# A change to a kernel

A Trainium2 kernel in Tile for eight cores. Each change is traced through the code before it is run; then its result is given, and at the end why.

## The inputs

From the reference program:

~~~python
D_MODEL = 2048
BATCH = 1
SEQ = 256
DEPTH = 1
DEEPNORM_ALPHA = (2.0 * DEPTH) ** 0.25
DEEPNORM_BETA = (8.0 * DEPTH) ** -0.25
LN_EPS = 1e-5
RMS_EPS = 1e-6
ROPE_THETA = 10000.0
NEG_INF = -1e30
Q_BLOCK = 128
D_FF = 5632
FFN_RES_WEIGHT = 0.5
MLA_HEADS = 8
MLA_Q_RANK = 512
MLA_KV_RANK = 256
MLA_NOPE_DIM = 128
MLA_ROPE_DIM = 64
MLA_V_DIM = 128
NSA_HEADS = 8
NSA_KV_HEADS = 2
NSA_HEAD_DIM = 128
NSA_GROUP = NSA_HEADS // NSA_KV_HEADS
CMP_BLOCK = 32
CMP_STRIDE = 16
CMP_HIDDEN = 256
SEL_BLOCK = 64
SEL_TOPK = 16
WINDOW = 512
N_BRANCH = 3
FORCE_BONUS = 1e4
MIX_WIDTH = MLA_HEADS * MLA_V_DIM + NSA_HEADS * NSA_HEAD_DIM
NSA_KV_WIDTH = NSA_KV_HEADS * NSA_HEAD_DIM
IN_SIZES = (MLA_Q_RANK, MLA_KV_RANK, MLA_ROPE_DIM, NSA_HEADS * NSA_HEAD_DIM,
            NSA_KV_WIDTH, NSA_KV_WIDTH, NSA_KV_WIDTH, NSA_KV_WIDTH, NSA_KV_WIDTH, NSA_KV_WIDTH,
            N_BRANCH * NSA_HEADS)
IN_COLS = sum(IN_SIZES)
kernel_name = "hybrid_mla_nsa_macaron_deepnorm"
~~~

The reference program's inputs, by name, type and shape, before any split over the cores:

~~~text
x: bfloat16 [1, 256, 2048]
ffn1_w_gate: bfloat16 [1, 2048, 5632]
ffn1_w_up: bfloat16 [1, 2048, 5632]
ffn1_w_down: bfloat16 [1, 5632, 2048]
ln1_g: bfloat16 [1, 2048]
ln1_b: bfloat16 [1, 2048]
w_in: bfloat16 [1, 2048, 3416]
mla_q_norm_g: bfloat16 [1, 512]
mla_w_uq: bfloat16 [1, 512, 1536]
mla_kv_norm_g: bfloat16 [1, 256]
mla_w_ukv: bfloat16 [1, 256, 2048]
nsa_gate_b: bfloat16 [1, 24]
nsa_cmp_pe_k: bfloat16 [1, 32, 128]
nsa_cmp_w1_k: bfloat16 [1, 4096, 256]
nsa_cmp_w2_k: bfloat16 [1, 256, 128]
nsa_cmp_pe_v: bfloat16 [1, 32, 128]
nsa_cmp_w1_v: bfloat16 [1, 4096, 256]
nsa_cmp_w2_v: bfloat16 [1, 256, 128]
w_out: bfloat16 [1, 2048, 2048]
ln2_g: bfloat16 [1, 2048]
ln2_b: bfloat16 [1, 2048]
ffn2_w_gate: bfloat16 [1, 2048, 5632]
ffn2_w_up: bfloat16 [1, 2048, 5632]
ffn2_w_down: bfloat16 [1, 5632, 2048]
ln3_g: bfloat16 [1, 2048]
ln3_b: bfloat16 [1, 2048]
~~~

## The kernel

This version passes the check below. Parts that the changes do not touch are left out, as marked.

~~~python
import contextlib
import ml_dtypes
import numpy as np
from concourse import mybir, bass
import concourse.tile as tile
AX = ("core_a", "core_b", "hbm")
BF = mybir.dt.bfloat16
F32 = mybir.dt.float32
AF = mybir.ActivationFunctionType
OP = mybir.AluOpType
AXX = mybir.AxisListType.X
ALL = [list(range(8))]
ALPHA = 2.0 ** 0.25
NEG = -1e30
def input_shard_spec():
    col = (None, None, AX)
    return {
        "ffn1_w_gate": col, "ffn1_w_up": col, "ffn1_w_down": (None, AX, None),
        "ffn2_w_gate": col, "ffn2_w_up": col, "ffn2_w_down": col,
        "mla_w_uq": col, "mla_w_ukv": col, "w_out": col,
        "ln3_g": (None, AX), "ln3_b": (None, AX),
    }
# ... lines 23 to 25 left out
    def cs(d):
        half = d // 2
        inv = np.float32(10000.0) ** (-np.arange(half, dtype=np.float32) * np.float32(2.0 / d))
        ang = inv[:, None] * pos[None, :]
        c, sn = np.cos(ang), np.sin(ang)
        return np.concatenate([c, c], 0), np.concatenate([sn, -sn], 0)
# ... lines 32 to 53 left out
def kernel(tc, ins, outs):
    nc = tc.nc
    pe, act, dve, pool, sp = nc.tensor, nc.scalar, nc.vector, nc.gpsimd, nc.sync
    SYNC = mybir.DependencyInfo(mybir.DependencyClass.Sync, mybir.DependencyReason.DATA)
# ... lines 58 to 61 left out
    def load(dst, src, after=None, eng=None):
        d = (eng or sp).dma_start(out=dst, in_=src)
        if after is not None:
            tc.add_manual_dep(d.ins, after.ins.name, SYNC, reason="pace the load")
        return d
    with tc.sbuf_pool(name="sb", bufs=1) as sb, tc.psum_pool(name="ps", bufs=1) as pp, \
            tc.sbuf_pool(name="wk", bufs=1) as wk:
        def T(shape, dt=BF, name=None, tag=None, bufs=1):
            return sb.tile(shape, dt, name=name, tag=tag or name, bufs=bufs)
        def W(shape, dt=BF, name=None, tag=None, bufs=2):
            return wk.tile(shape, dt, name=name, tag=tag or name, bufs=bufs)
        def PS(shape=(128, 512), dt=F32, tag="acc", bufs=6):
            return pp.tile(list(shape), dt, name=tag, tag=tag, bufs=bufs)
        def PM(shape=(128, 512), dt=F32):
            return PS(shape, dt, "mis", 2)
        xT = T([128, 16, 256], name="xT", tag="xT8")
        hgA = T([128, 8, 768], name="hgA")
        hgB = T([128, 8, 640], name="hgB")
        zg = T([128, 8, 2, 256], name="zg")
        sg1 = T([128, 9, 4], F32, name="sg1")
        sg2 = T([128, 9, 4], F32, name="sg2")
# ... lines 83 to 87 left out
        cG = T([128, 8, 60], name="cG")
        yG = hgB[:].rearrange("p r f -> p (r f)")[:, 0:4096].rearrange("p (j r f) -> p j r f", j=2, r=8)
        oG = yG
        og = zg
        xv = ins["x"][0]
        def gu_views(pre):
            return (ins[pre + "_w_gate"][0].rearrange("(k p) f -> p k f", p=128),
                    ins[pre + "_w_up"][0].rearrange("(k p) f -> p k f", p=128))
        def alloc_ffn(n):
            return dict(
                wA=T([128, 16, 2, 384], name="wA" + n, tag="wA"),
                wB=T([128, 16, 2, 320], name="wB" + n, tag="wB"),
                dD=T([128, 5, 2048], name="dD" + n, tag="dD"),
                dC=T([128, 8, 256], name="dC" + n, tag="dC"),
                wC=T([128, 16, 2, 64], name="wC" + n, tag="wC"))
# ... lines 103 to 106 left out
        def load_x(a, b, after=None):
            d = sp.dma_start(out=xT[:, a:b, :], in_=xv[:, 128 * a:128 * b], transpose=True)
            if after is not None:
                tc.add_manual_dep(d.ins, after.ins.name, SYNC, reason="pace the load")
        def load_B(f, gv, uv, k0, k1, after=None, eng=None):
            load(f["wB"][:, k0:k1, 0, :], gv[:, k0:k1, 384:704], after, eng)
            return load(f["wB"][:, k0:k1, 1, :], uv[:, k0:k1, 384:704], after, eng)
        def load_A(f, gv, uv, k0, k1, after=None, eng=None):
            load(f["wA"][:, k0:k1, 0, :], gv[:, k0:k1, 0:384], after, eng)
            return load(f["wA"][:, k0:k1, 1, :], uv[:, k0:k1, 0:384], after, eng)
        for a, b in ((0, 2), (2, 4)):
            load_x(a, b)
        load_A(f1, g1v, u1v, 0, 1, eng=act)
        load_A(f1, g1v, u1v, 1, 2, eng=act)
        for k in range(2, 8, 2):
            load_A(f1, g1v, u1v, k, k + 2, eng=act)
            load_B(f1, g1v, u1v, k - 2, k, eng=act)
        load_B(f1, g1v, u1v, 6, 8, eng=act)
        load_A(f1, g1v, u1v, 8, 10, eng=act)
        misc = T([128, 316], name="misc")
        rope = T([128, 4, 256], name="rope")
        sel = T([128, 3], name="sel")
        vecs = T([128, 128], name="vecs")
        pes = T([64, 128], name="pes")
        pp_id = pool.partition_id()
        gateb = T([128, 3], name="gateb")
        ln3g = T([128, 256], name="ln3g")
        ln3b = T([128, 256], name="ln3b")
        ident = misc[:, 0:128]
        causal = misc[:, 128:256]
        cadd = misc[:, 256:286].rearrange("p (t k) -> p t k", t=2)
        cmul = misc[:, 286:316].rearrange("p (t k) -> p t k", t=2)
        cos128, sin128 = rope[:, 0, :], rope[:, 1, :]
        cos64, sin64 = rope[0:64, 2, :], rope[0:64, 3, :]
        ones = T([128, 128], name="ones")
        dve.memset(ones[:], 1.0)
        wz = T([128, 256], name="wz")
        dve.memset(wz[:], 0.0)
        ones_d = T([128, 1], name="ones_d")
        dve.memset(ones_d[:], 1.0 / 2048)
        mhalf = T([128, 4], F32, name="mhalf")
        dve.memset(mhalf[:], -0.5)
        for t_, e_ in ((sg1, 1e-5), (sg2, 1e-5)):
            dve.memset(t_[:, 8, :], 0.0)
            dve.memset(t_[:, 8, 1:4:2], e_)
        dve.memset(sg3[:, :, 8, :], 0.0)
        dve.memset(sg3[:, :, 8, 2:3], 2048 * 4e-5)
        kc = T([128, 264], name="kc")
        dve.memset(kc[:, 256:264], 0.0)
        pv = dve.partition_id()
        recv = [hgA, hgB, zg, sg1, sg2, sg3, rG, cG]
        NS = 32
        pA = T([128, 16, 128], name="pA", tag="w4")
        pP = T([128, 16, 256], name="pP", tag="w8")
        pQ = T([128, 16, 128], name="pQ")
        wv = ins["w_in"][0].rearrange("(k p) f -> p k f", p=128)
        sid = sp.partition_id()
        a_col = sp.snap(sid * 128 + ((sid + 1) // 8) * 2392)
        p_col = sp.snap(1856 + (sid % 6) * 256)
        q_col = sp.snap(832 + sid * 128)
        l0 = sp.snap((sid % 4) * 1024)
        f2 = None
        g2v, u2v = gu_views("ffn2")
        JORD = [2 * r + j for j in range(2) for r in range(8)]
        ALLT = slice(0, 256)
        NSC = 128.0 ** -0.5
        with contextlib.ExitStack() as stack:
            stack.enter_context(tc.manual_schedule())
            def gather(dst, src, pat="R p f -> S p R f"):
                s = sems.pop(0)
                n = cc.remote_dma_broadcast_einops(dst, src, remote_sem=s, repeat=pat)
                cc.wait_inc(s, n, acquire=[dst])
            def a2a(dst, src, pat="R p S f -> S p R f"):
                s = sems.pop(0)
                n = cc.remote_dma_broadcast_einops(dst, src, remote_sem=s, rearrange=pat)
                cc.wait_inc(s, n, acquire=[dst])
            def preload(func):
                d = W([128, 1], F32, name="pre")
                act.activation(d[:], mhalf[:, 0:1], func)
            def warm(n, wt=None, start=True):
                if wt is None:
                    wt = PM()[:, 0:256]
                for _ in range(n):
                    r = pe.matmul(wt, lhsT=ones[:], rhs=wz[:], start=start, stop=True, skip_group_check=True)
                return r
            def small_products(ps, col, w, gb, k):
                pe.matmul(ps[:, 2 * col:2 * col + 2], lhsT=w, rhs=gb[:, k, :], start=(col == 0 and k == 0), stop=(k == 15),
                          skip_group_check=True)
            def up_A(p1, wA, k, rhs, first, last):
                for i in range(3):
                    for s in range(2):
                        r = pe.matmul(p1[i][:, 256 * s:256 * s + 256], lhsT=wA[:, k, s, 128 * i:128 * i + 128],
                                  rhs=rhs, start=(first and s == 0), stop=(last and s == 1), skip_group_check=True)
                return r
            def up_B(p2, wB, k, rhs, first, last):
                for i in range(2):
                    for s in range(2):
                        pe.matmul(p2[i][:, 256 * s:256 * s + 256], lhsT=wB[:, k, s, 128 * i:128 * i + 128],
                                  rhs=rhs, start=(first and s == 0), stop=(last and s == 1), skip_group_check=True)
            def up_C(p, wC, k, rhs, first, last):
                pe.matmul(p[:, 0:256], lhsT=wC[:, k].rearrange("p s f -> p (s f)"), rhs=rhs, start=first, stop=last)
            def copy_C(f):
                for c in range(4):
                    act.copy(f["wC"][:, 4 * c:4 * c + 4], f["wB"][:, 4 * c:4 * c + 4, :, 256:320])
            def glu(dst, gp, up, w=128):
                sg = W([128, 256], name="sg")
                act.activation(sg[0:w], gp, AF.Silu)
                for d, s in dst:
                    r = dve.tensor_tensor(d, up[:, s], sg[0:w, s], OP.mult)
                return r
            hA = T([128, 3, 256], name="hA1", tag="hA")
            hB = T([128, 2, 256], name="hB1", tag="hB")
            h5 = T([128, 256], name="h5")
            p1 = [PS() for _ in range(3)]
            warm(11)
            p2 = [PS() for _ in range(3)]
            def copy_C1(k):
                dve.tensor_copy(f1["wC"][:, k:k + 2], f1["wB"][:, k:k + 2, :, 256:320])
            def up_C1(k):
                up_C(p2[2], f1["wC"], k, xT[:, k, :], k == 0, k == 15)
            def up_A1(k):
                return up_A(p1, f1["wA"], k, xT[:, k, :], k == 0, k == 15)
            def up_B1(k):
                copy_C1(k)
                for kk in (k, k + 1):
                    up_B(p2, f1["wB"], kk, xT[:, kk, :], kk == 0, kk == 15)
# ... lines 233 to 261 left out
            for i in range(3):
                hA1 = glu([(hA[:, i, :], ALLT)], p1[i][:, 0:256], p1[i][:, 256:512])
            load(misc[:], misc_d[:, :], up5, pool)
            for n, nm in enumerate(("ln1_g", "ln1_b", "ln2_g", "ln2_b")):
# ... lines 266 to 269 left out
            load(pes[32:64, :], ins["nsa_cmp_pe_v"][0], up5, pool)
            cc = stack.enter_context(tc.collective(replica_groups=ALL, shared_outs=[t[:] for t in recv], sems=NS))
            sems = list(cc.sems)
            for k in range(8, 16, 2):
                act.copy(f1["wC"][:, k:k + 2], f1["wB"][:, k:k + 2, :, 256:320])
            for k in range(8, 16):
                up_B(p2, f1["wB"], k, xT[:, k, :], False, k == 15)
            for i in range(2):
                hB1 = glu([(hB[:, i, :], ALLT)], p2[i][:, 0:256], p2[i][:, 256:512])
            for k in range(8, 16):
                up_C1(k)
            glu([(h5[64 * u:64 * u + 64], ALLT) for u in range(2)], p2[2][0:64, 0:256], p2[2][64:128, 0:256], 64)
            preload(AF.Exp)
            ident32 = T([128, 128], F32, name="ident32")
# ... lines 284 to 299 left out
            own = T([128, 4, 2], F32, name="own")
            dve.tensor_copy(own[:], vq[:, :, bass.ds(2 * pv, 2)])
            gA = T([128, 1], F32, name="gA")
            gcol = dve.snap(pv + 64)
            dve.tensor_copy(gA[:], vT[:, bass.ds(gcol, 1)])
            aown = T([128, 4, 2], F32, name="aown")
            dve.tensor_scalar(aown[:], own[:], ALPHA, None, OP.mult)
            bown = T([128, 4, 2], F32, name="bown")
            dve.tensor_scalar(bown[:], own[:], 2 * ALPHA, None, OP.mult)
            xa1 = T([128, 2, 256], F32, name="xa1", tag="xa")
            dve.tensor_scalar(xa1[:], xT[:, bass.ds(2 * pv, 2), :], ALPHA, None, OP.mult)
            def pre_gain(xa, n, eng=dve):
                xg = T([128, 2, 256], F32, name="xg%d" % n, tag="xg")
                for j in range(2):
                    eng.tensor_scalar(xg[:, j, :], xa[:, j, :], own[:, 2 * n, j:j + 1], None, OP.mult)
                return xg
            xg1 = pre_gain(xa1, 0)
            hg1 = T([128, 2], F32, name="hg1")
            dve.tensor_scalar(hg1[:], own[:, 0, :], 0.5, None, OP.mult)
            load(pP[:], wv[:, :, bass.ds(p_col, 256)])
            wuq = T([128, 4, 192], name="wuq")
            wukv = T([128, 2, 256], name="wukv")
            w2 = T([128, 2, 2, 128], name="w2")
            def load_Q(a, b, after=None):
                return load(pQ[:, 4 * a:4 * b, :], wv[:, 4 * a:4 * b, bass.ds(q_col, 128)], after)
            load(sel[:], sel_d[:, :].rearrange("p (c b) -> p c b", b=3)[:, bass.ds(sid, 1), :])
            load(gateb[:], ins["nsa_gate_b"][0].rearrange("(b h) -> b h", h=8)[:, bass.ds(sid, 1)]
                 .rearrange("b h -> (b h)").partition_broadcast(128))
            load(wukv[:], ins["mla_w_ukv"][0].rearrange("(k p) f -> p k f", p=128))
            load_Q(0, 1)
            ys = T([128, 2, 8, 256], name="ys", tag="x8")
            def down1(bk, S, j, i, **flags):
                w = f1["dD"][:, i, 256 * S + 128 * j:256 * S + 128 * j + 128]
                pe.matmul(bk[S // 2][:, 256 * (S % 2):256 * (S % 2) + 256], lhsT=w, rhs=hA[:, i, :] if i < 3 else hB[:, i - 3, :],
                          skip_group_check=True, **flags)
            def down1_half(bk, j, first):
                for g in range(2):
                    for v in range(2):
                        for u in range(2):
                            pe.matmul(bk[2 * g + u][:, 256 * v:256 * v + 256],
                                      lhsT=f1["dC"][64 * u:64 * u + 64, 2 * g + v, 128 * j:128 * j + 128],
                                      rhs=h5[64 * u:64 * u + 64, :], start=(first and v == 0), stop=False, skip_group_check=True)
            def put(bk, S, j, ts=slice(0, 256)):
                if S % 2:
                    pv_ = bk[S // 2][:].rearrange("p (s f) -> p s f", s=2)
                    f = act.copy if S % 4 == 3 else dve.tensor_copy
                    return f(ys[:, j, S - 1:S + 1, ts], pv_[:, :, ts])
            def total(j, y, ts=slice(0, 256)):
                for r in range(8):
                    pe.matmul(y[:, ts], lhsT=ident, rhs=yG[:, j, r, ts], start=(r == 0 and ts.start == 0), stop=(r == 7),
                              skip_group_check=True)
            zq_i = []
            def send_z(y, j, ts, coef, xa, xg, cg, z, zs, zq=None):
                zi = dve.scalar_tensor_tensor(zs[:, j, ts], y[:, ts], cg[:, j:j + 1], xg[:, j, ts], OP.mult, OP.add)
                gather(zg[:, :, j, ts], zs[:, j, ts])
                dve.scalar_tensor_tensor(z[:, j, ts], y[:, ts], coef, xa[:, j, ts], OP.mult, OP.add)
                if zq is None:
                    zq = W([128, 2, 256], name="zq", tag="f1k", bufs=6)
                act.activation(zq[:, 1, ts], z[:, j, ts], AF.Square)
                zq_i.append(act.copy(zq[:, 0, ts], z[:, j, ts]))
                return zi, zq
            def add_stats(j, zq, stp):
                for s in (1, 0):
                    for t in range(2):
                        r = pe.matmul(stp[:, 2 * t + s:2 * t + s + 1], lhsT=zq[:, s, 128 * t:128 * t + 128], rhs=ones_d[:],
                                  start=(j == 0 and s == 1 and t == 0), stop=(j == 1), skip_group_check=True)
                return r
            TH = (slice(0, 128), slice(128, 256))
            bk = [PS() for _ in range(4)]
            for S in range(8):
                for i in range(3):
                    down1(bk, S, 0, i, start=(S % 2 == 0 and i == 0), stop=False)
            down1_half(bk, 0, False)
            for S in range(8):
                for i in range(3, 5):
                    down1(bk, S, 0, i, start=False, stop=(i == 4 and S % 2 == 1))
                pi = put(bk, S, 0)
            a2a(yG[:, 0], ys[:, 0])
            for c in range(0, 16, 8):
                load(pA[:, c:c + 8, :], wv[:, c:c + 8, bass.ds(a_col, 128)], pi)
            bk = [PS() for _ in range(4)]
            down1_half(bk, 1, True)
            z1 = T([128, 2, 256], F32, name="z1", tag="z")
            zs1 = T([128, 2, 256], name="zs1", tag="zs")
            y0 = PS()
            for ts in TH:
                for S in range(8):
                    for i in range(5):
                        w = f1["dD"][:, i, 256 * S + 128:256 * S + 256]
                        pe.matmul(bk[S // 2][:, 256 * (S % 2) + ts.start:256 * (S % 2) + ts.stop], lhsT=w,
                                  rhs=hA[:, i, ts] if i < 3 else hB[:, i - 3, ts], start=False, stop=(i == 4 and S % 2 == 1),
                                  skip_group_check=True)
                    pi = put(bk, S, 1, ts)
                a2a(yG[:, 1, :, ts], ys[:, 1, :, ts])
                if ts.start == 0:
                    total(0, y0)
                    zi, zq0 = send_z(y0, 0, ALLT, 0.5, xa1, xg1, hg1, z1, zs1)
            def send_stats(stp, sg_):
                st = W([128, 4], F32, name="st")
                sti = dve.tensor_copy(st[:], stp[:, 0:4])
                gather(sg_[:, 0:8], st[:])
                return sti
            def stats(sg_):
                tot = W([128, 2, 2], F32, name="tot")
                dve.tensor_reduce(tot[:].rearrange("p a b -> p (a b)"), sg_.rearrange("p r f -> p f r"), AXX, OP.add)
                var = W([128, 2], F32, name="var")
                for t in range(2):
                    dve.scalar_tensor_tensor(var[:, t:t + 1], tot[:, t, 0:1], tot[:, t, 0:1], tot[:, t, 1:2], OP.mult, OP.subtract)
                dve.tensor_scalar(var[:], var[:], -1.0, 1e-5, OP.mult, OP.max)
                rstd = W([128, 2], F32, name="rstd")
                pool.tensor_tensor(rstd[:], var[:], mhalf[:, 0:2], OP.pow)
                return tot, var, rstd
            def spread(cols, dst):
                bp = PM()
                for t in range(2):
                    pe.matmul(bp[:, 128 * t:128 * t + 128], lhsT=cols[t].to_broadcast([128, 128]), rhs=ident32[:],
                              start=(t == 0), stop=(t == 1), skip_group_check=True)
                if dst is not None:
                    act.copy(dst[:], bp[:, 0:256])
                return bp[:, 0:256]
            def token_rows(sg_, n):
                tot, var, rstd = stats(sg_[:])
                rm = W([128, 2, 2], F32, name="rm")
                dve.tensor_copy(rm[:, 0], rstd[:])
                dve.tensor_tensor(rm[:, 1], tot[:, :, 0], rstd[:], OP.mult)
                hl = W([128, 2, 4], name="hl")
                rmf = rm[:].rearrange("p c t -> p (c t)")
                dve.tensor_copy(hl[:, 0], rmf)
                dve.tensor_tensor(hl[:, 1], rmf, hl[:, 0], OP.subtract)
                rb = T([128, 256], F32, name="rb%d" % n, tag="rb")
                mrb = T([128, 256], F32, name="mrb%d" % n, tag="mrb")
                bp = PM()
                for c in range(2):
                    for t in range(2):
                        for h in range(2):
                            pe.matmul(bp[:, 256 * c + 128 * t:256 * c + 128 * t + 128],
                                      lhsT=hl[:, h, 2 * c + t:2 * c + t + 1].to_broadcast([128, 128]), rhs=ident,
                                      start=(c == t == h == 0), stop=(h == 1), skip_group_check=True)
                act.copy(rb[:], bp[:, 0:256])
                act.copy(mrb[:], bp[:, 256:512])
                return rb, mrb
            def own_x(z, rb, mrb, g, b, out, eng=dve, js=(0, 1)):
                for j in js:
                    t = W([128, 256], F32, name="tg", tag="f1k", bufs=6)
                    eng.tensor_tensor(t[:], z[:, j, :], rb[:], OP.mult)
                    eng.tensor_tensor(t[:], t[:], mrb[:], OP.subtract)
                    eng.tensor_scalar(out[:, j, :], t[:], g[:, j:j + 1], b[:, j:j + 1], OP.mult, OP.add)
            wps = PM()
            tiles = [pP[:, :, 0:128], pP[:, :, 128:256], pA[:], pQ[:]]
            def smalls(cs, a=0, b=16):
                for c in cs:
                    for k in range(a, b):
                        small_products(wps, c, tiles[c][:, k, :], gb[0], k)
            def shift_rows(wpv, n):
                nwx = W([128, 3, 6], name="nwx")[:, 0:n]
                dve.tensor_scalar(nwx[:, :, 0:2], wpv[:, :, 0:1].to_broadcast([128, n, 2]), -1.0, None, OP.mult)
                dve.tensor_copy(nwx[:, :, 3:5], wpv[:, :, 1:2].to_broadcast([128, n, 2]))
                dve.scalar_tensor_tensor(nwx[:, :, 2], wpv[:, :, 0], -1.0, nwx[:, :, 0], OP.mult, OP.subtract)
                dve.tensor_tensor(nwx[:, :, 5], wpv[:, :, 1], nwx[:, :, 3], OP.subtract)
                pt = PS([128, n, 128], BF)
                for c in range(n):
                    pe.transpose(pt[0:6, c, :], nwx[:, c, :], ident)
                nwT = W([6, 3, 128], name="nwT")[:, 0:n]
                act.copy(nwT, pt[0:6])
                return nwT
            pb = PS()
            pa = PS()
            pq = PS()
            outp = [pb[:, 0:256], pb[:, 256:512], pa[:, 0:256], pq[:, 0:256]]
            def proj(cs, j, a=0, b=8):
                for k in JORD[8 * j + a:8 * j + b]:
                    for c in cs:
                        pe.matmul(outp[c], lhsT=tiles[c][:, k, :], rhs=zg[:, k // 2, k % 2, :], start=(k == 0 and c != 1),
                                  stop=False, skip_group_check=True)
            def proj_k(c, ks_):
                for k in ks_:
                    pe.matmul(outp[c], lhsT=tiles[c][:, k, :], rhs=zg[:, k // 2, k % 2, :], start=(k == 0), stop=False,
                              skip_group_check=True)
            smalls((0, 1))
            y1 = PS()
            total(1, y1, TH[0])
            zi, zq1 = send_z(y1, 1, TH[0], 0.5, xa1, xg1, hg1, z1, zs1)
            for c in range(0, 4, 2):
                r = 128 - 32 * c
                load(rope[0:r, c:c + 2], rope_d[0:r, :].rearrange("p (a f) -> p a f", a=4)[:, c:c + 2], zi)
            proj((0, 1), 0, 0, 3)
            total(1, y1, TH[1])
            zi, _ = send_z(y1, 1, TH[1], 0.5, xa1, xg1, hg1, z1, zs1, zq1)
            proj((0, 1), 0, 3, 7)
            stp = PM()
            add_stats(0, zq0, stp)
            add_stats(1, zq1, stp)
            sti = send_stats(stp, sg1)
            proj((0, 1), 0, 7, 8)
            smalls((2,))
            w1 = T([128, 2, 8, 256], name="w1", tag="xT8")
            for i, nm in ((1, "nsa_cmp_w1_v"), (0, "nsa_cmp_w1_k")):
                load(w1[:, i], ins[nm][0][bass.ds(l0, 1024), :].rearrange("(l p) f -> p l f", p=128), zq_i[-1])
            load_Q(1, 4, zq_i[-1])
            proj((0, 1), 1, 0, 3)
            nw012 = shift_rows(wps[:, 0:6].rearrange("p (c b) -> p c b", b=2), 3)
            proj((0, 1), 1, 3, 7)
            tot, var, rstd = stats(sg1[:])
            tk = W([128, 2, 6], name="tk", bufs=1)
            dve.tensor_copy(tk[:, :, 0:3:2], tot[:, :, 0:1].to_broadcast([128, 2, 2]))
            dve.tensor_tensor(tk[:, :, 1:2], tot[:, :, 0:1], tk[:, :, 0:1], OP.subtract)
            rb = T([128, 256], F32, name="rb1", tag="rb")
            std = W([128, 2, 1], F32, name="std", bufs=1)
            dve.tensor_tensor(std[:, :, 0], var[:], rstd[:], OP.mult)
            dve.tensor_copy(tk[:, :, 3:6:2], std[:].to_broadcast([128, 2, 2]))
            dve.tensor_tensor(tk[:, :, 4:5], std[:], tk[:, :, 3:4], OP.subtract)
            spread([rstd[:, t:t + 1] for t in range(2)], rb)
            ptk = PS([128, 2, 128], BF)
            for t in range(2):
                pe.transpose(ptk[0:6, t, :], tk[:, t, :], ident)
            tkT = W([6, 256], name="tkT", bufs=1)
            dve.tensor_copy(tkT[:], ptk[0:6].rearrange("p t f -> p (t f)"))
            def shift(c):
                pe.matmul(outp[c], lhsT=(nw012[:, c] if c < 3 else nw3_[:, 0]), rhs=tkT[:], start=False, stop=True, skip_group_check=True)
            proj((0, 1), 1, 7, 8)
            shift(0)
            shift(1)
            proj((2,), 0)
            proj((2,), 1)
            shift(2)
            kvS = T([128, 2, 4, 256], name="kvS")
            for i in range(2):
                dve.tensor_tensor(kvS[:, i, 0, :], outp[i], rb[:], OP.mult)
                if i == 0:
                    act.copy(kvS[:, i, 1:4, :], kvS[:, i, 0, :].unsqueeze(1).to_broadcast([128, 3, 256]))
                else:
                    kvi = dve.tensor_copy(kvS[:, i, 1:4, :], kvS[:, i, 0, :].unsqueeze(1).to_broadcast([128, 3, 256]))
            a2a(kvG, kvS[:].rearrange("p a b f -> p (a b) f"))
            mr = W([128, 2], F32, name="mrs")
            dve.tensor_tensor(mr[:], tot[:, :, 0], rstd[:], OP.mult)
            mrb = T([128, 256], F32, name="mrb1", tag="mrb")
            aS = T([128, 2, 256], name="aS")
            ca = W([128, 256], F32, name="ca", tag="f1k", bufs=6)
            dve.tensor_tensor(ca[:], outp[2], rb[:], OP.mult)
            hi = act.activation(aS[:, 0, :], ca[:], AF.Identity, scale=gA[:])
            gather(aG[:, 0], aS[:, 0, :])
            sqA = W([128, 256], name="sqA")
            act.activation(sqA[:], ca[:], AF.Square)
            lo = dve.scalar_tensor_tensor(aS[:, 1, :], ca[:], gA[:], aS[:, 0, :], OP.mult, OP.subtract)
            smalls((3,), 0, 8)
            proj_k(3, range(0, 8))
            rp = PM()
# ... lines 547 to 550 left out
            rSi = dve.tensor_copy(rS[:], rp[:, 0:2])
            gather(rG[:], rS[:])
            load(wuq[:], ins["mla_w_uq"][0].rearrange("(k p) f -> p k f", p=128), kvi)
            gather(aG[:, 1], aS[:, 1, :])
            smalls((3,), 8, 16)
            proj_k(3, range(8, 16))
            nw3_ = shift_rows(wps[:, 6:8].rearrange("p (c b) -> p c b", b=2), 1)
            qs = T([128, 256], name="qs")
            def rope_steps(dst, src, co, si, d, eng):
                h = d // 2
                n = "p" if eng is pool else "d"
                t1 = W([128, 256], name="rt1" + n)[0:d]
                t2 = W([128, 256], name="rt2" + n)[0:d]
                yield eng.tensor_tensor(t1, src, co, OP.mult)
                yield eng.tensor_tensor(t2[0:h, :], src[h:d], si[h:d], OP.mult)
                yield eng.tensor_tensor(t2[h:d, :], src[0:h], si[0:h], OP.mult)
                yield eng.tensor_tensor(dst, t1, t2, OP.add)
            def rope_T(dst, src, co, si, d, eng=dve):
                return list(rope_steps(dst, src, co, si, d, eng))[-1]
# ... lines 570 to 572 left out
            f2 = alloc_ffn("2")
            def load_A2(c0, c1, after, halves=(0, 1)):
                for c in range(c0, c1):
                    kk = slice(JORD[2 * c], JORD[2 * c + 1] + 1, 2)
                    for s in halves:
                        load(f2["wA"][:, kk, s, :], (g2v, u2v)[s][:, kk, 0:384], after)
            ka = T([128, 2, 8, 15], name="ka")
            lq = dve.snap((pv % 4) * 8)
            lq1 = dve.snap((pv % 4) * 8 + 256)
            kvf = kvG.rearrange("p r f -> p (r f)")
            def window(i, win):
                wv3 = win.rearrange("p (i s) -> p s i", s=16)[:, 0:8, :]
                return dve.tensor_tensor(ka[:, i], wv3, peT[:, i, bass.ds(lq, 8)].unsqueeze(2).to_broadcast([128, 8, 15]), OP.add)
            class Branch:
                def __init__(self, bank):
                    self.bank = bank
                def scores(self, pairs):
                    sc = self.bank
                    pe.matmul(sc[:, 0:128], lhsT=ident, rhs=causal, start=True, stop=False, skip_group_check=True)
                    pe.matmul(sc[:, 256:384], lhsT=ident, rhs=causal, start=False, stop=False, skip_group_check=True)
                    for n, (a, b) in enumerate(pairs):
                        lst = n == len(pairs) - 1
                        pe.matmul(sc[:, 0:128], lhsT=a[:, 0:128], rhs=b[:, 0:128], start=False, stop=False, skip_group_check=True)
                        pe.matmul(sc[:, 128:384], lhsT=a[:, 128:256], rhs=b, start=False, stop=lst, skip_group_check=True)
                    self.reg = [sc[:, 0:128], sc[:, 128:384]]
                def maxima(self, scale):
                    mx = W([128, 2], F32, name="mx", bufs=4)
                    for t in range(2):
                        dve.tensor_reduce(mx[:, t:t + 1], self.reg[t], AXX, OP.max, negate=True)
                    if scale is not None:
                        dve.tensor_tensor(mx[:], mx[:], scale[:], OP.mult)
                    self.p = W([128, 384], name="p", bufs=3)
                    self.sm = W([128, 2], F32, name="sm", bufs=4)
                    self.preg = [self.p[:, 0:128], self.p[:, 128:384]]
                    for t in range(2):
                        act.activation(self.preg[t], self.reg[t], AF.Exp, bias=mx[:, t:t + 1],
                                       scale=1.0 if scale is None else scale[:, t:t + 1], accum_out=self.sm[:, t:t + 1])
                def normal(self, gate, eng):
                    rc = W([128, 2], F32, name="rc", bufs=4)
                    dve.reciprocal(rc[:], self.sm[:])
                    for t in range(2):
                        if gate is None:
                            eng.tensor_scalar(self.preg[t], self.preg[t], rc[:, t:t + 1], None, OP.mult)
                        else:
                            eng.tensor_scalar(self.preg[t], self.preg[t], rc[:, t:t + 1], gate[:, t:t + 1], OP.mult, OP.mult)
                def turn(self, bank):
                    self.tp = bank([128, 3, 128], BF)
                    for n in range(3):
                        pe.transpose(self.tp[:, n, :], self.p[:, 128 * n:128 * n + 128], ident)
                def fetch(self, eng):
                    self.pT = W([128, 3, 128], name="pT", bufs=3)
                    (act.copy if eng is act else eng.tensor_copy)(self.pT[:], self.tp[:])
                def values(self, v, oT, ofirst, olast):
                    pT = self.pT
                    pe.matmul(oT[:, 0:256], lhsT=v[0], rhs=pT[:, 0:2, :], start=ofirst, stop=False, skip_group_check=True)
                    pe.matmul(oT[:, 128:256], lhsT=v[1], rhs=pT[:, 2, :], start=False, stop=olast, skip_group_check=True)
            vt = T([128, 2, 2, 128], name="vt")
            ks = T([128, 2, 256], name="ks")
            oS = T([128, 2, 256], name="oS")
            qn_p, on, om, sc_n, sc_w, sc_m = (PS() for _ in range(6))
            kn_p = om[:, 256:512]
            qv_p = qn_p
            Bs, Bw, Bm = Branch(sc_n), Branch(sc_w), Branch(sc_m)
            cps = PM()
            def hidden(i, first):
                for h in range(2):
                    for l in range(8):
                        pe.matmul(cps[:, 30 * i + 15 * h:30 * i + 15 * h + 15], lhsT=w1[:, i, l, 128 * h:128 * h + 128],
                                  rhs=ka[:, i, l, :], start=first, stop=(l == 7), skip_group_check=True)
                        first = False
            def mla_q(h):
                for k in range(4):
                    pe.matmul(qn_p[:, 0:256], lhsT=wuq[:, k, 0:128], rhs=aG[:, h, k, :], start=(h == 0 and k == 0), stop=(h == 1 and k == 3), skip_group_check=True)
            def mla_k(h):
                for k in range(2):
                    pe.matmul(kn_p, lhsT=wukv[:, k, 0:128], rhs=aG[:, h, 4 + k, :], start=(h == 0 and k == 0), stop=(h == 1 and k == 1),
                              skip_group_check=True)
            window(1, kvf[:, bass.ds(lq1, 240)])
            rope_T(ks[:, 1, :], kvG[:, 4, :], cos128, sin128, 128, pool)
            hidden(1, True)
            shift(3)
            warm(3, sc_n[:, 0:256])
            rope_T(kc[:, 0:256], kvG[:, 0, :], cos128, sin128, 128)
            window(0, kc[:, bass.ds(lq, 240)])
            hidden(0, False)
            cS = T([128, 60], name="cS")
            csi = act.copy(cS[:], cps[:, 0:60])
            vp = PM([128, 2, 2, 128], BF)
            for i, r in enumerate((3, 5)):
                for t in range(2):
                    pe.transpose(vp[:, i, t, :], kvG[:, r, 128 * t:128 * t + 128], ident)
            act.copy(vt[:], vp[:])
            dve.scalar_tensor_tensor(qs[:], outp[3], NSC, rb[:], OP.mult, OP.mult)
            rq = rope_steps(qT[:], qs[:], cos128, sin128, 128, dve)
            next(rq), next(rq)
            ms = W([128, 4], F32, name="ms")
            dve.tensor_reduce(ms[:, 0:2], rG[:, 4:6, :].rearrange("p r f -> p f r"), AXX, OP.add)
            dve.tensor_reduce(ms[:, 2:4], rG[:, 0:4, :].rearrange("p r f -> p f r"), AXX, OP.add)
            dve.tensor_scalar(ms[:, 0:2], ms[:, 0:2], 1.0 / 256, 1e-6, OP.mult, OP.add)
            dve.tensor_scalar(ms[:, 2:4], ms[:, 2:4], 1.0 / 512, 1e-6, OP.mult, OP.add)
            gather(cG[:], cS[:])
            for i, nm in enumerate(("nsa_cmp_w2_k", "nsa_cmp_w2_v")):
                load(w2[:, i], ins[nm][0].rearrange("(k p) f -> p k f", p=128), csi)
# ... lines 676 to 693 left out
            xa2 = T([128, 2, 256], F32, name="xa2", tag="xa")
            own_x(z1, rb, mrb, aown[:, 0, :], aown[:, 1, :], xa2, pool, (0,))
            Bw.scores([(qT[:], ks[:, 1, :])])
            for k in range(4):
                pe.matmul(om[0:64, 0:256], lhsT=wuq[:, k, 128:192], rhs=aG[:, 0, k, :], start=False, stop=(k == 3), skip_group_check=True)
            gl = W([128, 2, 3], F32, name="gl")
            dve.tensor_tensor(gl[:], gp[:, 0:6].rearrange("p (t b) -> p t b", t=2), gateb[:].unsqueeze(1).to_broadcast([128, 2, 3]), OP.add)
            gt = T([128, 2, 3], F32, name="gt")
            act.activation(gt[:], gl[:], AF.Tanh, scale=0.5)
            qr0 = T([64, 256], name="qr0")
            act.copy(qr0[:], om[0:64, 0:256])
            Bs.scores([(qT[:], ks[:, 0, :])])
            mla_q(0)
            mla_k(1)
            hk = dve.snap((pv // 4) * 4)
            hx = W([128, 60], F32, name="hx")
            dve.tensor_reduce(hx[:], cG[:, bass.ds(hk, 4), :].rearrange("p r f -> p f r"), AXX, OP.add)
            hu = W([128, 60], F32, name="hu")
            dve.tensor_tensor(hu[:], hx[:], hx[:], OP.mult)
            dve.tensor_scalar(gt[:], gt[:], 0.5, 0.5, OP.mult, OP.add)
            dve.tensor_scalar(hu[:], hu[:], 0.044715, 1.0, OP.mult, OP.add)
            dve.tensor_tensor(gt[:, :, 0], gt[:, :, 0], cmul[:, :, 0], OP.mult)
            dve.tensor_tensor(hu[:], hu[:], hx[:], OP.mult)
# ... lines 717 to 720 left out
            mla_q(1)
            dve.tensor_scalar(hu[:], hu[:], 0.5, 0.5, OP.mult, OP.add)
            hh = W([128, 60], name="hh")
            dve.tensor_tensor(hh[:], hu[:], hx[:], OP.mult)
# ... lines 725 to 731 left out
            vcc = T([15, 128], name="vcc")
            act.copy(kcc[:], c2[:, 0:15])
            qn = T([128, 256], F32, name="qn")
            act.copy(qn[:], qn_p[:, 0:256])
            act.copy(vcc[:], c2[0:15, 128:256])
            qr = T([64, 256], name="qr")
            rope_T(qr[:], qr0[:], cos64, sin64, 64)
# ... lines 739 to 749 left out
            for t in range(2):
                for k in range(2):
                    pe.matmul(qv_p[:, 256 + 128 * t:384 + 128 * t], lhsT=aG[:, 0, 4 + k, 128 * t:128 * t + 128], rhs=wukv[:, k, 128:256],
                              start=False, stop=(t == 1 and k == 1), skip_group_check=True)
            mx = W([128, 2], F32, name="mx", bufs=4)
            dve.tensor_reduce(mx[:], scv, AXX, OP.max, negate=True)
            pc = W([128, 2, 15], F32, name="pc")
            sm = W([128, 2], F32, name="sm", bufs=4)
            for t in range(2):
                act.activation(pc[:, t, :], scv[:, t, :], AF.Exp, bias=mx[:, t:t + 1], accum_out=sm[:, t:t + 1])
            Bw.normal(gt[:, :, 2], pool)
            Bm.maxima(qscale)
            rc = W([128, 2], F32, name="rc", bufs=4)
            dve.reciprocal(rc[:], sm[:])
            Bs.turn(PM)
            Bs.fetch(dve)
            pcb = W([128, 2, 15], name="pcb")
            for t in range(2):
                dve.tensor_scalar(pcb[:, t, :], pc[:, t, :], rc[:, t:t + 1], gt[:, t, 0:1], OP.mult, OP.mult)
            wp2 = PS()
            def smalls2(n0, n1):
                for k in JORD[n0:n1]:
                    for c in range(4):
                        small_products(wp2, c, f2["wA"][:, k, c % 2, 128 * (c // 2):128 * (c // 2) + 128], gb[1], k)
# ... lines 774 to 780 left out
            dve.tensor_copy(pcT[:], tp[0:15].rearrange("p t f -> p (t f)"))
            xt = W([128, 256], F32, name="tg", tag="f1k", bufs=6)
            pool.tensor_tensor(xt[:], z1[:, 1, :], rb[:], OP.mult)
            pool.tensor_tensor(xt[:], xt[:], mrb[:], OP.subtract)
            vm = T([128, 2, 128], name="vm")
# ... lines 786 to 789 left out
            pe.matmul(on[:, 0:256], lhsT=vcc[:], rhs=pcT[:], start=False, stop=True, skip_group_check=True)
            for ts, cp in zip(TH, (act.copy, act.copy)):
                cp(oS[:, 1, ts], on[:, ts])
                gather(oG[:, 1, :, ts], oS[:, 1, ts])
            pool.tensor_scalar(xa2[:, 1, :], xt[:], aown[:, 0, 1:2], aown[:, 1, 1:2], OP.mult, OP.add)
            Bm.normal(None, dve)
            warm(2, wp2[:, 256:512])
# ... lines 797 to 799 left out
            Bm.values([vm[:, 0, :], vm[:, 1, :]], om, True, True)
            act.copy(oS[:, 0, TH[1]], om[:, TH[1]])
            oi = dve.tensor_copy(oS[:, 0, TH[0]], om[:, TH[0]])
            for ts in TH:
                gather(oG[:, 0, :, ts], oS[:, 0, ts])
            xg2 = pre_gain(xa2, 1, pool)
            load_A2(4, 5, oi, (1,))
# ... lines 807 to 809 left out
            smalls2(3, 5)
            y2 = [[PS(), PS()], [PS()]]
            z2 = T([128, 2, 256], F32, name="z2", tag="z")
            zs2 = T([128, 2, 256], name="zs2", tag="zs")
            def outp2(j, h, ts):
                y = y2[j][0 if j else ts.start // 128]
                for r in range(8):
                    pe.matmul(y[:, ts], lhsT=wo[:, 8 * h + r, 128 * j:128 * j + 128], rhs=oG[:, h, r, ts],
                              start=(h == 1 and r == 0 and (j == 0 or ts.start == 0)), stop=(h == 0 and r == 7), skip_group_check=True)
            for ts in TH:
                outp2(0, 1, ts)
                outp2(1, 1, ts)
            zq = [None, None]
            for n, ts in enumerate(TH):
                outp2(0, 0, ts)
                z2t, zq[0] = send_z(y2[0][n], 0, ts, 1.0, xa2, xg2, own[:, 2, :], z2, zs2, zq[0])
            load_A2(6, 7, z2t, (0,))
            outp2(1, 0, ALLT)
            smalls2(5, 10)
            z2i, zq[1] = send_z(y2[1][0], 1, ALLT, 1.0, xa2, xg2, own[:, 2, :], z2, zs2)
            p1 = [PS() for _ in range(2)]
            def g1(ts, k, n):
                for i in range(2):
                    for s in range(2):
                        pe.matmul(p1[i][:, 256 * s + ts.start:256 * s + ts.stop], lhsT=f2["wA"][:, k, s, 128 * i:128 * i + 128],
                                  rhs=zg[:, k // 2, k % 2, ts], start=(ts.start == n == s == 0), stop=False, skip_group_check=True)
            for n, k in enumerate(JORD[0:7]):
                g1(TH[0], k, n)
            stp = PM()
            add_stats(0, zq[0], stp)
            stm = add_stats(1, zq[1], stp)
            sti2 = send_stats(stp, sg2)
            for n, k in enumerate(JORD[7:8]):
                g1(TH[0], k, 7 + n)
            load_A2(6, 7, z2i, (1,))
            load_A2(7, 8, stm)
            for c in range(4):
                load_B(f2, g2v, u2v, 4 * c, 4 * c + 4, sti2)
            for n, k in enumerate(JORD[0:8]):
                g1(TH[1], k, n)
            smalls2(8, 12)
            for i in range(2):
# ... lines 852 to 868 left out
            def fin_A():
                i, gu, sg = pend.pop(0)
                dve.scalar_tensor_tensor(hA[:, i, :], gu[:, 1, :], nw2[:, 2 * i + 1, 1:2], sg[:], OP.add, OP.mult)
                gather(hgA[:, :, 256 * i:256 * i + 256], hA[:, i, :])
# ... lines 873 to 900 left out
            def up_3(i, k):
                for s in range(2):
                    pe.matmul(p2[i][:, 256 * s:256 * s + 256], lhsT=up3[i][:, k, s, :], rhs=x2T[:, k, :],
                              start=(k == 0 and s == 0), stop=(k == 15 and s == 1), skip_group_check=True)
# ... lines 905 to 928 left out
            def downA(t, i, r0=0, r1=8):
                for r in range(r0, r1):
                    pe.matmul(yt[t][:, 0:256], lhsT=hgA[:, r, 256 * i + 128 * t:256 * i + 128 * t + 128],
                              rhs=dA[:, r, i, :], start=False, stop=False, skip_group_check=True)
            def downB(t, last=True):
                for r in range(8):
                    for i in range(2):
                        pe.matmul(yt[t][:, 0:256], lhsT=hgB[:, r, 256 * i + 128 * t:256 * i + 128 * t + 128],
                                  rhs=dA[:, r, 3 + i, :], start=False, stop=(last and r == 7 and i == 1), skip_group_check=True)
            oF = T([128, 2, 256], name="oF")
            ov = outs[0][0].rearrange("(t p) (r f) -> t p r f", p=128, f=256)
            def fin_a(t):
                st3 = W([128, 6], F32, name="st3")
                dve.bn_stats(st3[:], yt[t][:, 0:256])
                gather(sg3[:, t, 0:8], st3[:])
            def fin_b(t):
                mv = W([128, 2], F32, name="mv3")
                dve.bn_aggr(mv[:], sg3[:, t].rearrange("p r f -> p (r f)"))
                rstd = W([128, 1], F32, name="rstd3")
                pool.tensor_tensor(rstd[:], mv[:, 1:2], mhalf[:, 0:1], OP.pow)
                zc = W([128, 256], F32, name="zc", tag="f1k", bufs=6)
                dve.scalar_tensor_tensor(zc[:], yt[t][:, 0:256], mv[:, 0:1], ln3g[:], OP.subtract, OP.mult)
                return zc, rstd
            def fin_c(t, zc, rstd):
                return dve.scalar_tensor_tensor(oF[:, t, :], zc[:], rstd[:, 0:1], ln3b[:], OP.mult, OP.add)
            def fin_d(t, p0=0, p1=128):
                gather(og[p0:p1, :, t, :], oF[p0:p1, t, :])
            def fin_e(t, p0=0, p1=128, q=sp):
                return q.dma_start(out=ov[t][p0:p1], in_=og[p0:p1, :, t, :])
# ... lines 958 to 979 left out
            tc.add_manual_dep(fin_e(0, 96, 128, act).ins, oi1.ins.name, SYNC, reason="pace the store")
# ... lines 981 to 986 left out
~~~

## The check

Each version is built for the chip and then run in the instruction-level simulator with its race detector on. The run must end, and the outputs must be finite and agree with the reference within bounds. A version can fail by a data race, a semaphore race, a deadlock, NaN or inf, wrong values, a read of memory that it has not written, or a refusal by the build. The simulator fills memory that was never written with NaN and refuses most reads of bytes that still belong to an earlier tile. Tile gives a tile its slot at its first write; tiles of one tag take their slots in the order in which the code first writes them, while other ready work may be reordered; a deadlock over slots is found when the kernel is built. The race detector takes semaphore waits and drains, with what follows from them, as order. Queue order serves between TensorE's matmuls and transposes, except in the row-tile case below; on another engine it does not order a compute instruction's write after an earlier compute instruction's read, whatever the distance. It also counts as data races, when nothing orders them, two engines on one PSUM bank and 32-partition quadrant, reads included; two matmuls from different row tiles of one tiling mode into one bank and quadrant; and two Pool instructions in which different Q7 cores both read or both write the same 16 partitions, the cores being counted from each operand's start partition. A wait on an engine's compute instruction covers its earlier compute instructions. Most reads of SBUF or PSUM bytes last written under another tensor's name are refused, padding included.

## Change 1, to the kernel above

~~~diff
--- before.py
+++ after.py
@@ -155,7 +155,7 @@
         dve.memset(kc[:, 256:264], 0.0)
         pv = dve.partition_id()
         recv = [hgA, hgB, zg, sg1, sg2, sg3, rG, cG]
-        NS = 32
+        NS = 33
         pA = T([128, 16, 128], name="pA", tag="w4")
         pP = T([128, 16, 256], name="pP", tag="w8")
         pQ = T([128, 16, 128], name="pQ")
@@ -339,10 +339,10 @@
                             pe.matmul(bk[2 * g + u][:, 256 * v:256 * v + 256],
                                       lhsT=f1["dC"][64 * u:64 * u + 64, 2 * g + v, 128 * j:128 * j + 128],
                                       rhs=h5[64 * u:64 * u + 64, :], start=(first and v == 0), stop=False, skip_group_check=True)
-            def put(bk, S, j, ts=slice(0, 256)):
+            def put(bk, S, j, ts=slice(0, 256), f=None):
                 if S % 2:
                     pv_ = bk[S // 2][:].rearrange("p (s f) -> p s f", s=2)
-                    f = act.copy if S % 4 == 3 else dve.tensor_copy
+                    f = f or (act.copy if S % 4 == 3 else dve.tensor_copy)
                     return f(ys[:, j, S - 1:S + 1, ts], pv_[:, :, ts])
             def total(j, y, ts=slice(0, 256)):
                 for r in range(8):
@@ -375,13 +375,14 @@
                     down1(bk, S, 0, i, start=False, stop=(i == 4 and S % 2 == 1))
                 pi = put(bk, S, 0)
             a2a(yG[:, 0], ys[:, 0])
-            for c in range(0, 16, 8):
-                load(pA[:, c:c + 8, :], wv[:, c:c + 8, bass.ds(a_col, 128)], pi)
+            def load_pA(a, b, after):
+                load(pA[:, a:b, :], wv[:, a:b, bass.ds(a_col, 128)], after)
+            load_pA(0, 8, pi)
             bk = [PS() for _ in range(4)]
             down1_half(bk, 1, True)
             z1 = T([128, 2, 256], F32, name="z1", tag="z")
             zs1 = T([128, 2, 256], name="zs1", tag="zs")
-            y0 = PS()
+            y0 = W([128, 256], F32, name="y0", tag="f1k", bufs=6)
             for ts in TH:
                 for S in range(8):
                     for i in range(5):
@@ -389,11 +390,17 @@
                         pe.matmul(bk[S // 2][:, 256 * (S % 2) + ts.start:256 * (S % 2) + ts.stop], lhsT=w,
                                   rhs=hA[:, i, ts] if i < 3 else hB[:, i - 3, ts], start=False, stop=(i == 4 and S % 2 == 1),
                                   skip_group_check=True)
-                    pi = put(bk, S, 1, ts)
+                    pi = put(bk, S, 1, ts, act.copy)
                 a2a(yG[:, 1, :, ts], ys[:, 1, :, ts])
                 if ts.start == 0:
-                    total(0, y0)
-                    zi, zq0 = send_z(y0, 0, ALLT, 0.5, xa1, xg1, hg1, z1, zs1)
+                    for th in TH:
+                        dve.tensor_reduce(y0[:, th], yG[:, 0, :, th].rearrange("p r f -> p f r"), AXX, OP.add)
+                        dve.scalar_tensor_tensor(zs1[:, 0, th], y0[:, th], hg1[:, 0:1], xg1[:, 0, th], OP.mult, OP.add)
+                        gather(zg[:, :, 0, th], zs1[:, 0, th])
+                    dve.scalar_tensor_tensor(z1[:, 0, :], y0[:], 0.5, xa1[:, 0, :], OP.mult, OP.add)
+            zq0 = W([128, 2, 256], name="zq", tag="f1k", bufs=6)
+            act.activation(zq0[:, 1, :], z1[:, 0, :], AF.Square)
+            act.copy(zq0[:, 0, :], z1[:, 0, :])
             def send_stats(stp, sg_):
                 st = W([128, 4], F32, name="st")
                 sti = dve.tensor_copy(st[:], stp[:, 0:4])
@@ -482,6 +489,7 @@
             for c in range(0, 4, 2):
                 r = 128 - 32 * c
                 load(rope[0:r, c:c + 2], rope_d[0:r, :].rearrange("p (a f) -> p a f", a=4)[:, c:c + 2], zi)
+            load_pA(8, 12, zi)
             proj((0, 1), 0, 0, 3)
             total(1, y1, TH[1])
             zi, _ = send_z(y1, 1, TH[1], 0.5, xa1, xg1, hg1, z1, zs1, zq1)
@@ -491,12 +499,14 @@
             add_stats(1, zq1, stp)
             sti = send_stats(stp, sg1)
             proj((0, 1), 0, 7, 8)
-            smalls((2,))
+            smalls((2,), 0, 12)
             w1 = T([128, 2, 8, 256], name="w1", tag="xT8")
+            load_pA(12, 16, zq_i[-1])
             for i, nm in ((1, "nsa_cmp_w1_v"), (0, "nsa_cmp_w1_k")):
                 load(w1[:, i], ins[nm][0][bass.ds(l0, 1024), :].rearrange("(l p) f -> p l f", p=128), zq_i[-1])
             load_Q(1, 4, zq_i[-1])
             proj((0, 1), 1, 0, 3)
+            smalls((2,), 12, 16)
             nw012 = shift_rows(wps[:, 0:6].rearrange("p (c b) -> p c b", b=2), 3)
             proj((0, 1), 1, 3, 7)
             tot, var, rstd = stats(sg1[:])
~~~

### Trace

1. The diff, hunk by hunk.
   - `NS = 33`: one more semaphore taken by `tc.collective`.
   - `put(..., f=None)`: the caller may choose the engine that evacuates the bank pair into `ys`.
   - The `pA` loads become `load_pA(0, 8, pi)`, with two later pieces. The SBUF tile `pA` has tag `w4`.
   - `y0` moves from PSUM tag `acc` to an SBUF fp32 tile, tag `f1k`, 1024 B per partition.
   - The j=1 `put` calls all use `act.copy`. `total(0, y0)` and `send_z(y0, ...)` become, per half, a DVE reduce, a `zs1` write and a gather. Then come one `z1` write and, after the loop, the `zq0` writes on ScalarE.
   - `load_pA(8, 12, zi)` follows the rope loads.
   - `smalls((2,), 0, 12)`, `load_pA(12, 16, zq_i[-1])` and `smalls((2,), 12, 16)` are split around `proj((0, 1), 1, 0, 3)`.

2. Do the semaphores still suffice? Each `gather` and `a2a` does `sems.pop(0)`. The old `send_z(y0, 0, ALLT, ...)` popped once; the new loop over `TH` pops twice. The net growth is 1, and 32 becomes 33. Some gathers may lie in the left-out lines, but those are unchanged, so the difference is exact. Every transfer keeps its own semaphore, so no two transfers share a wait. The chip has 256 semaphores per core, so 33 is not near that count; the builder's own limit is not printed.

3. Are the two new gathers well formed? `zs1[:, 0, th]` is [128, 128] and `zg[:, :, 0, th]` is [128, 8, 128]. These are the shapes of the existing call `send_z(y1, 1, TH[0], ...)`, with j changed from 1 to 0. The first covers tokens 0..127 and the second 128..255, disjoint. `proj` reads `zg[:, k // 2, k % 2, :]` over all 256 tokens, so its j=0 trips rely on both acquires, and each `wait_inc` acquires its own half. Both are traced before `proj`. Complete coverage.

4. Is the reduce right? `yG[:, 0, :, th]` is [128, 8, 128]; rearranged to `p f r` it is [128, 128, 8], and AXX folds the last axis r. The output `y0[:, th]` is [128, 128]. It holds the sum over the eight sources, as the identity matmuls of `total` did. The input is bf16 and the output fp32, so no low-precision output is accumulated. First trip 0:128, last trip 128:256: all 256 columns are written before `z1` reads `y0[:]`. The values agree apart from rounding order.

5. Who writes those `yG` bytes? `a2a(yG[:, 0], ys[:, 0])`, with acquire on the same `dst`, comes before the DVE reads in program order. The name is the `hgB` view that `total` also read. DVE now reads a received tile directly, as it does with `sg1` in `stats`. The reader has an acquire in front of it.

6. Can a peer overwrite `yG[:, 0]` while DVE reads it? `oG` aliases `yG`, and `gather(oG[:, 0, :, ts], ...)` writes there later. Formerly the PE read was followed by `y0`, `zs1` and the gather. Now reduce th0 feeds the `zs1` write and its gather, and reduce th1 feeds the second. A peer reaches its `oG[:, 0]` sends only through attention results, which need every core's `zg`, j=0 second half included, because `proj` sums all k and `outp` feeds `kvS` and `aS`. Each reduce therefore precedes, by completion waits and receive semaphores, any remote write to its bytes. The removed PE read leaves no unguarded reader.

7. Same-engine dependencies on DVE: the reduce writes `y0`, and the next instruction reads it. The Trainium skill's Vector page warns that the DRAIN does not make such a read-after-write safe without a semaphore. Here `y0` is a Tile tile, and Tile places the waits for the dependencies it traces. `y0`, `xg1` and `zs1` are SBUF tiles starting at partition 0, so the two-input quadrant hazard does not arise. `hg1[:, 0:1]` is an fp32 [P, 1] scalar. All operands are legal.

8. Does the `acc` rotation deadlock with one tile fewer? Number the tiles in first-write order: `p1` 0-2, `p2` 3-5, first `bk` 6-9, second `bk` 10-13, `y1` 14, `pb` 15, first `pt` 16, `ptk` 17, `pa` 18, `pq` 19, second `pt` 20. Taking six back: `y1` follows tile 8 (`bk[2]` of j=0), `pb` follows 9, `pt` follows 10, `ptk` 11, `pa` 12, `pq` 13, second `pt` follows `y1`. The j=0 banks are evacuated by `put(bk, S, 0)`, the j=1 banks by the ScalarE puts before `y1` exists, and `y1` by `send_z`. From tile 20 on, the six-back pairs are the old ones. No cycle.

9. Does `f1k` with six slots close? Printed order: `y0`, `zq0`, `zq1`, `ca`, then the `tg` tiles and so on. `y0` is last read by the `z1` STT, and `zq0` by `add_stats(0, zq0, stp)`, long before a seventh tile. Slot bytes are the same: 256 × 4 = 1024 for `y0`, 2·256·2 = 1024 for `zq`. Space does not grow.

10. The ScalarE puts: at S=1 `bk[0]` goes to `ys[:, 1, 0:2, ts]`, at S=3 `bk[1]` to 2:4, at S=5 `bk[2]` to 4:6, at S=7 `bk[3]` to 6:8. ScalarE may read fp32 PSUM and write bf16 SBUF. Do PE and ScalarE meet in one bank? In the second half PE writes columns of the same tiles that ScalarE read in the first, for example `bk[0]` columns 128:256 after the TH[0] copy. It is one tensor, and Tile serializes same-bank pairs of two engines. Also no `start=True` falls there; `down1_half(bk, 1, True)` cleared the bits before. Both halves keep their partial sums.

11. Is `zq0` complete? `[:, 1, :]` holds squares and `[:, 0, :]` the copy, both from `z1[:, 0, :]`, written before. `zq_i` loses its first entry, but the printed uses are `zq_i[-1]` after `y1`'s sends, whose entries are still appended. The old j=0 `zi` had no printed reader before `y1` reassigns it.

12. The `pA` pieces: 0:8, 8:12 and 12:16 tile the 16 blocks. `smalls((2,), 0, 12)` reads k = 0..11, all loaded above it; `smalls((2,), 12, 16)` reads 12..15, loaded above it; `proj((2,), 0)` comes later still. Accumulation: for column 2 `start` is false always, since only `col == 0 and k == 0` clears, so k=0 overwrites on clear bits and k=15 stops. Nothing between the pieces starts a group in `wps`, and `shift_rows` reads it afterwards.

13. Can those loads close a cycle on the queues? `load_pA(8, 12, zi)` waits on the `zs1` write of `y1` TH[0], whose PE work precedes. `load_pA(12, 16, ...)` waits on the ScalarE copy of TH[1], whose PE total and DVE write precede `smalls`. Neither producer needs column 2. PE merely waits.

14. Weighing: the riskiest new access is the DVE read of `yG[:, 0]`, closed by `acquire=[dst]` before it and by the `zs1` gathers after it. The extra semaphore matches the extra gather, slots and accumulation bits close, and no printed line leads to a fault. The forecast is that the version passes, with the residue in the left-out lines.

Verdict before the run: it passes the check (chance of passing: 89 in 100).

### Result

The version passed the check.

## Why change 1 passed

A near version read memory that it had not written, or went out of bounds:

~~~text
concourse.bass_interp.WorkerFailure: Worker process crashed during simulation: 1 (exit code 1), 2 (exit code 1), 3 (exit code 1), 4 (exit code 1), 5 (exit code 1), 7 (exit code 1), 8 (exit code 1)
Worker 1 raised RuntimeError: Attempt to read data for sbuf tensor pA_167 (id: 33) accessed memory that's uninitialized
(The other workers' errors are in this exception's `raised`, and on stderr.)
~~~

From that version to this one:

~~~diff
--- before.py
+++ after.py
@@ -500,5 +500,5 @@
             sti = send_stats(stp, sg1)
             proj((0, 1), 0, 7, 8)
-            smalls((2,))
+            smalls((2,), 0, 12)
             w1 = T([128, 2, 8, 256], name="w1", tag="xT8")
             load_pA(12, 16, zq_i[-1])
@@ -507,4 +507,5 @@
             load_Q(1, 4, zq_i[-1])
             proj((0, 1), 1, 0, 3)
+            smalls((2,), 12, 16)
             nw012 = shift_rows(wps[:, 0:6].rearrange("p (c b) -> p c b", b=2), 3)
             proj((0, 1), 1, 3, 7)
~~~

The place that could most easily have broken is the late load of `pA`. The change delays `load_pA(8, 12, zi)` and `load_pA(12, 16, zq_i[-1])`, while PE reads `pA[:]` as `tiles[2]` through `smalls` and `proj`. Each read of a block must stand after the load that writes it, because a read written earlier has no producer to wait for.

In this version `smalls((2,), 0, 12)` stands above `load_pA(12, 16, zq_i[-1])` and reads only blocks 0 to 11, loaded by the two earlier pieces. `smalls((2,), 12, 16)` stands below that load, and `proj((2,), 0)` comes later still.

The near version kept `smalls((2,))`, whose defaults are a=0 and b=16, above the last load. It stopped with "sbuf tensor pA_167 ... accessed memory that's uninitialized". The message names the tensor, not the instruction, but the two versions differ only in how that call is split, and blocks 12 to 15 are the only ones that it read above their load. The message gives the rule of unwritten reads; the code gives the order.

The split keeps the sum: `start=(col == 0 and k == 0)` is false for column 2, so the second part adds to the first, and `shift_rows` reads `wps` only afterwards.

The trace in hindsight. Step 12 decided it: it matched each `smalls` range of column 2 to the loads printed above it, which is exactly where the near version failed. Recounted: `NS` grows by one and so do the pops; blocks 0:8, 8:12 and 12:16 make 16; the `acc` pairs of step 8 follow from the printed order. That numbering and the `f1k` order of step 9 rest partly on left-out lines, which may hold tiles of those tags; step 11 also reaches only the printed uses, while the difference in step 2 is exact because the left-out lines are unchanged. The pass settles those doubts for the simulator and the build, not for the chip.

To carry over. When one load is cut into pieces and a later piece is moved down, compare the index range of every reader with the pieces issued above it in program order, including readers that use default ranges such as `smalls((2,))`.
